# A change to a kernel

A Trainium2 kernel in raw Bass. Each change is traced through the code before it is run; then its result is given, and at the end why.

## The inputs

From the reference program:

~~~python
D_MODEL = 1024
BATCH = 1
SEQ = 256
DEPTH = 2
CHUNK = 128
N_SGU_GROUPS = 8
SGU_WIDTH = D_MODEL
SGU_GROUP = SGU_WIDTH // N_SGU_GROUPS
DIFF_HEAD_DIM = 64
N_DIFF_HEADS = D_MODEL // (2 * DIFF_HEAD_DIM)
DIFF_QK_WIDTH = N_DIFF_HEADS * 2 * DIFF_HEAD_DIM
DIFF_V_WIDTH = N_DIFF_HEADS * 2 * DIFF_HEAD_DIM
Q_BLOCK = 128
ROPE_THETA = 10000.0
N_BRANCH = 2
IN_WIDTH = 2 * SGU_WIDTH + 2 * DIFF_QK_WIDTH + DIFF_V_WIDTH + N_BRANCH * D_MODEL
SPLITS = [SGU_WIDTH, 2 * SGU_WIDTH, 2 * SGU_WIDTH + DIFF_QK_WIDTH,
          2 * SGU_WIDTH + 2 * DIFF_QK_WIDTH,
          2 * SGU_WIDTH + 2 * DIFF_QK_WIDTH + DIFF_V_WIDTH]
D_FF = 2816
ALPHA = (2.0 * DEPTH) ** 0.25
BETA = (8.0 * DEPTH) ** -0.25
LN_EPS = 1e-5
CHUNK_2 = 64
HEAD_DIM = 64
NORM_EPS = 1e-6
D_RWKV = D_MODEL // 2
N_RWKV_HEADS = D_RWKV // HEAD_DIM
D_CONV = D_MODEL // 2
CONV_WIDTH = 31
LORA_DECAY = 64
LORA_ICLR = 64
LORA_GATE = 128
GN_EPS = 1e-5 * HEAD_DIM
CONV_LN_EPS = 1e-5
N_C_LAYERS = DEPTH // 2
def setup_inputs(seed=0):
    out = dict(first_inputs(seed))
    for name, value in second_inputs(seed + 1).items():
        if name != "x":
            out[name + "_2"] = value
    return out
def setup_inputs(seed=0):
    import zlib
    import numpy as np
    out = dict(_drawn_inputs(seed))
    spreads = {}
    factors = {'gate_b': 8.0,
     'sgu_ln_g': 8.0,
     'sgu_ln_b': 8.0,
     'sgu_b': 8.0,
     'diff_ln_g': 8.0,
     'a_lnx_g_2': 4.812,
     'a_lnx_b_2': 3.525,
     'b_ln_g_2': 3.396,
     'b_ln_b_2': 3.613,
     'c_q_norm_g_2': 7.673,
     'c_k_norm_g_2': 8.0}
    for name, (base, spread) in spreads.items():
        noise = np.random.default_rng([zlib.crc32(name.encode()), seed]).standard_normal(out[name].shape)
        drawn = base * np.exp(spread * noise) if base else spread * noise
        out[name] = __import__('jax').numpy.asarray(drawn.astype(out[name].dtype))
    for name, factor in factors.items():
        out[name] = (out[name] * factor).astype(out[name].dtype)
    return out
~~~

## The kernel

This version passes the check below. Parts that the changes do not touch are left out, as marked.

~~~python
import math
from contextlib import ExitStack, contextmanager
import numpy as np
import concourse.bass as bass
import concourse.mybir as mybir
P = 128
T = 256
TB = T // P
D = 1024
KT = D // P
FF = 2816
STEP = 256
STEPS = FF // STEP
DEPTH = 2
HALF = 512
SLOTS = 6
UNIT = 2048
LN_EPS = 1e-5
RMS_EPS = 1e-6
ALPHA = (2.0 * DEPTH) ** 0.25
GROUPS = 8
DHEADS = 8
HD = 64
ROPE_THETA = 10000.0
NEG = -1e30
IN1 = 7168
COL_U, COL_Q, COL_V, COL_G = 0, 2048, 4096, 5120
RH = 8
LORA = 256
RW = 512
# ... lines 31 to 36 stand in the diff
DIFF_GENS = (11, 7)
class Counts:
    def __init__(self, engine, held):
        self.engine, self.held, self.loops = engine, held, []
        self.seen = {n: 1 for n in STARTED}
    def so_far(self, name):
        v = self.seen.get(name, 0)
        for i, per_pass in self.loops:
            if per_pass.get(name, 0):
                v = i * per_pass[name] + v
        return v
    def count(self, name, k=1):
        self.seen[name] = self.seen.get(name, 0) + k
    def next(self, name, k=1):
        self.count(name, k)
        return self.so_far(name)
    def hold(self):
        self.engine.sem_inc(self.held, 1)
    @contextmanager
    def loop(self, n, which):
        per_pass = PER_PASS.get(which, {})
        before = dict(self.seen)
        self.hold()
        with self.engine.Fori(0, n) as i:
            self.loops.append((i, per_pass))
            yield i
            self.loops.pop()
        grew = {k: v - before.get(k, 0) for k, v in self.seen.items() if v != before.get(k, 0)}
        assert grew == per_pass, (which, grew)
        for k, v in grew.items():
            self.seen[k] = before.get(k, 0) + n * v
PER_PASS = {
    "sp ffn": {"lo0": 1, "lo1": 1, "lo2": 1},
    "act ffn": {"ld0": 32, "used0": 1, "ld1": 32, "used1": 1, "ht_tr": 1, "ld2": 16, "used2": 1},
    "dve ffn": {"hi0": 1, "used0": 1, "lo0": 1, "hi1": 1, "used1": 1, "lo1": 1, "h_silu": 2, "ht_hi": 1, "hi2": 1, "used2": 1,
        "lo2": 1},
    "pe ffn": {"lo0": 1, "lo1": 1, "h_ready": 1, "ht_ready": 1, "lo2": 1},
}
USED = ("x", "w_in", "gate_b", "sgu_ln_g", "sgu_ln_b", "sgu_w", "sgu_b", "lam", "diff_ln_g", "w_branch", "w_out",
        "ffn_w1", "ffn_w3", "ffn_w2", "ln_g", "ln_b",
        "norm_gains_2", "ffn_w_gate_2", "ffn_w_up_2", "ffn_w_down_2", "a_w_in_2", "a_shift_mu_2",
        "a_decay_up_2", "a_decay_base_2", "a_iclr_up_2", "a_iclr_base_2", "a_gate_up_2", "a_k_k_2", "a_k_a_2",
        "a_r_k_2", "a_lnx_g_2", "a_lnx_b_2", "b_conv_w_2", "b_conv_b_2", "b_ln_g_2", "b_ln_b_2", "ab_w_out_2",
        "c_w_in_2", "c_forget_bias_2", "c_q_norm_g_2", "c_k_norm_g_2", "c_w_out_2")
def program(nc, a, out):
    f32, f32r, bf16 = mybir.dt.float32, mybir.dt.float32r, mybir.dt.bfloat16
    ACT = mybir.ActivationFunctionType
    ALU = mybir.AluOpType
    X = mybir.AxisListType.X
    ds = bass.ds
    ctx = ExitStack()
    ctx.enter_context(nc.allow_non_contiguous_dma("small parameters"))
    def sb(name, shape, dt=f32):
        return ctx.enter_context(nc.sbuf_tensor(name, shape, dt))
# ... lines 91 to 94 left out
    wh = [sb(f"wh{s}", [P, UNIT], f32r)[:, :] for s in range(4)]
# ... lines 96 to 103 left out
    hTh = [sb("hTh", [P, 2, T], f32r)]
    hTl = [sb("hTl", [P, 2, T], f32r)]
# ... lines 106 to 117 left out
    bank = [ctx.enter_context(nc.psum_tensor(f"bank{i}", [P, HALF], f32)) for i in range(8)]
    def part(at, *shape):
        n = int(np.prod(shape))
# ... lines 121 to 131 left out
    for s, (f_at, h_at, l_at) in enumerate(((4096, 6144, 8192), (0, 10240, 12288)), 4):
        wf.append(part(f_at, UNIT))
        wh.append(over(f"wh{s}", h_at, UNIT)[:, :])
        wl.append(over(f"wl{s}", l_at, UNIT)[:, :])
    hTh.append(over("hTh1", 2048, 2, T))
    hTl.append(over("hTl1", 2560, 2, T))
# ... lines 138 to 171 left out
    new("held", "start_ld", "const_ld", "warm", "zeros", "first_hi", "first_lo", "half", "pre_var", "pre_rstd")
# ... lines 173 to 181 left out
    new("sq", "x_new", "done", "head_var", "head_rstd", "c_ld", "sel_ready", "fsq", "fabs", "fln", "cumT_ready", "eT1_tr", "eT1_ready")
# ... lines 183 to 188 left out
    SEM = {n: ctx.enter_context(nc.semaphore(n)) for n in names}
# ... lines 190 to 210 left out
    convw = part(14848, 4, 32)
    conv_b = part(14336, RW)
    k_grams = [part(at, 4, 2, P) for at in (0, 1024, 4096, 5120)]
    b_grams = [part(at, 4, P) for at in (10240, 10752, 8192, 8704)]
    w_s = part(13312, TB, RW)
    u_s = part(2048, TB, RW)
    y_rwkv = part(6144, TB, RW)
    y_conv = part(7168, TB, RW)
    y_sq = part(9216, TB, RW)
    yflat = y[:, :, :].rearrange("p b n -> p (b n)")
    def two(t):
        return t.rearrange("p (b n) -> p b n", b=TB)
    lora_q, lora_p, lora_m = (two(yflat[:, j * 512:(j + 1) * 512]) for j in range(3))
    loraT = yflat[:, 1536:2048].rearrange("p (w t) -> p w t", w=2)
    gluT = yflat[:, 0:4 * (CONV - 1 + T)].rearrange("p (c t) -> p c t", c=4)
    conv_g = yflat[:, 1152:1152 + RW]
    lora_up = hid[:, :, :].rearrange("p b n -> p (b n)")
    gate_up = sil[:, :, :].rearrange("p b n -> p (b n)")
    lnx_g, lnx_b = lora_up, gate_up
    k_k, k_a = (nc.alloc_sbuf_tensor_at(f"row{j}", [P, RW], f32, offset=hT_at + 4 * RW * j)[:, :] for j in range(2))
    mu_v, r_k = k_k, k_a
    gflat = gains[:, :, :].rearrange("p a n -> p (a n)")
    pair_t, pair_m = gflat[:, 0:P], gflat[:, P:2 * P]
    merge_m = [pair_m] + [gflat[:, (2 + m) * P:(3 + m) * P] for m in range(6)]
    gram_m = gflat[:, 8 * P:10 * P].rearrange("p (w t) -> p w t", w=2)
    cum_in, cum_ex = gflat[:, 10 * P:11 * P], gflat[:, 11 * P:12 * P]
    tot_m = gflat[:, 12 * P:12 * P + 2]
    h_sum, h_rstd, bonus = (gflat[:, 1544 + 16 * j:1560 + 16 * j] for j in range(3))
    tot_s = gflat[:, 1592:1596]
    state = k_k.rearrange("p (q n) -> p q n", q=4)
    N_t, D_t, DT_t, Z_t = ([wf[s][:, g * HALF:(g + 1) * HALF].rearrange("p (a t) -> p a t", a=4) for g in range(4)]
                           for s in (0, 3, 2, 1))
    rows_T = [nc.alloc_sbuf_tensor_at(f"rows_T{b}", [P, 4, 4, P], f32, offset=xT_at + 4 * KT * T * b) for b in range(TB)]
    ROW_A, ROW_R, ROW_B, ROW_K = range(4)
    start_bank, first_dt, z_bank, fill_bank = (1, 3, 4, 5), (6, 7, 4, 5), (1, 3), (0, 2)
    FILLS = [(kind, 4 * b + n if kind == "key" else 2 * b + n) for b in range(TB) for kind, count in (("beta", 2), ("key", 4))
             for n in range(count)]
    def merge_group(i):
        return 2 * (i // 12) + i % 2
    def merge_level(i):
        return i % 12 // 2 + 1
    def heads(t):
        return t.rearrange("p (h n) -> p h n", n=HD)
    def per_head(t):
        return t.rearrange("p (h a) -> p h a", a=1).broadcast_to([P, RH, HD])
    def both(t):
        return t.rearrange("p (a n) -> p a n", a=1).broadcast_to([P, TB, t.shape[1]])
    def four(t):
        return t.rearrange("p (a n) -> p a n", a=1).broadcast_to([P, 4, P])
    fqkT = part(0, 2, 8, T)
    fval = part(4096, TB, D)
    fgate = part(6144, TB, D)
    fsq_k = [fgate[:, b, HALF:D] for b in range(TB)]
    sel = part(12288, FOX, P)
# ... lines 265 to 271 stand in the diff
    fabs = hid.rearrange("p b n -> p (b n)")[0:FOX, 0:T]
# ... lines 273 to 279 stand in the diff
        c = Counts(sp, SEM["held"])
        def load(s, *pieces):
            sp.wait_ge(SEM[f"lo{s}"], c.so_far(f"lo{s}"))
            c.count(f"lo{s}")
            for dst, src in pieces:
                sp.dma_start(dst, src).then_inc(SEM[f"ld{s}"], 16)
        def rows(w):
            return w.rearrange("(k p) n -> p k n", p=P)
        def up_unit(w1, w3, j, s, h):
            dst = wf[s].rearrange("p (k n) -> p k n", k=4)
            load(s, *((dst[:, :, m * STEP:(m + 1) * STEP],
                       rows(w)[:, 4 * h:4 * h + 4, ds(j * STEP, STEP)]) for m, w in enumerate((w1, w3))))
        def up(w1, w3, j, s):
            for h in range(2):
                up_unit(w1, w3, j, s + h, h)
        def down(w2, j, s=2):
            load(s, (wf[s].rearrange("p (k n) -> p k n", k=2), rows(w2[ds(j * STEP, STEP), :])))
        def half_panel(w, col, s, h):
            load(s, (wf[s].rearrange("p (k n) -> p k n", k=4), rows(w)[:, 4 * h:4 * h + 4, ds(col, HALF)]))
        def panel(w, col, pair):
            for h in range(2):
                half_panel(w, col, 2 * pair + h, h)
        def ffn(w1, w3, w2, led=False, next_led=False, first=False):
            if not led:
                up(w1, w3, 0, 4)
            if not next_led:
                up(w1, w3, 1, 0)
            down(w2, 0)
            if first:
                constants_in()
            down(w2, STEPS - 1, 3)
            with c.loop(STEPS - 2, "sp ffn") as j:
                up(w1, w3, j + 2, 0)
                down(w2, j + 1)
        def constants_in():
            for dst, src in ((mhalf[:, :], a["c_mhalf"]), (cs, a["c_rope"]), (tri, a["c_tri"]), (laminit, a["c_laminit"]),
                             (negm_f, a["c_negm"]), (identb_f, a["c_identb"])):
                sp.dma_start(dst, src).then_inc(SEM["const_ld"], 16)
        sp.dma_start(ident[:, :], a["c_ident"]).then_inc(SEM["start_ld"], 16)
        sp.dma_start(x[:, :, :], a["x"][0].rearrange("(b p) n -> p b n", p=P)).then_inc(SEM["start_ld"], 16)
        for n in STARTED:
            sp.sem_inc(SEM[n], 1)
        for l in range(DEPTH):
            w1, w3, w2 = (a[n][l] for n in ("ffn_w1", "ffn_w3", "ffn_w2"))
            w_in, w_br, w_out = (a[n][l] for n in ("w_in", "w_branch", "w_out"))
            ffn(w1[0], w3[0], w2[0], first=l == 0)
            for n, pair in enumerate((2, 0, 1, 0, 1, 0, 1, 0, 1, 0, 1, 0, 1)):
                panel(w_in, n * HALF, pair)
            panel(w_br[0], 0, 0)
            panel(w_in, 13 * HALF, 1)
            panel(w_br[0], HALF, 1)
            for p in range(2):
                panel(w_br[1], p * HALF, p)
            sp.wait_ge(SEM["hb_ready"], c.next("hb_ready", TB))
# ... lines 334 to 364 left out
        load(4, (wf[4][:, 0:KT * FOX].rearrange("p (k n) -> p k n", k=KT), rows(wc)[:, :, 4 * D:4 * D + FOX]))
        for col, pair in ((HALF, 0), (D + HALF, 1), (2 * D + HALF, 0), (3 * D, 0), (3 * D + HALF, 1)):
            panel(wc, col, pair)
# ... lines 368 to 376 left out
    def _(pool):
# ... lines 378 to 425 left out
        copy = pool.tensor_copy
# ... lines 427 to 448 left out
            pool.dma_start(dst, src).then_inc(SEM["ab_ld"], 16)
        pool.wait_ge(SEM["pool"], c.next("pool"))
        def shift(dst, src, got):
            pool.wait_ge(SEM["q_ready"], c.next("q_ready"))
            pool.dma_start(dst[1:P, :, :], src[0:P - 1, :, :]).then_inc(SEM[got], 16)
            pool.dma_start(dst[0:1, 1, :], src[P - 1:P, 0, :]).then_inc(SEM[got], 16)
        shift(lora_p, lora_q, "prev0_ld")
        for dst, src in ((gate_up, a["a_gate_up_2"][0]), (k_a, bcast_row(a["a_k_a_2"], RW)),
                         (iclr_base, bcast_row(a["a_iclr_base_2"], RW))):
            pool.dma_start(dst, src).then_inc(SEM["ab_ld"], 16)
        shift(kp, kq, "prev1_ld")
        for dst, src in ((convw_rows[0:31, :], a["b_conv_w_2"][0]), (convw_rows[31:32, :], a["b_conv_b_2"]),
                         (mu_r, bcast_row(mu[0:1, 0:RW], RW))):
            pool.dma_start(dst, src).then_inc(SEM["ab_ld"], 16)
        pool.wait_ge(SEM["kk_ready"], c.next("kk_ready"))
        pool.dma_start(mu_v, bcast_row(mu[0:1, 2 * RW:3 * RW], RW)).then_inc(SEM["late_ld"], 16)
        power(h_rstd, h_sum, 16, "head_var", "head_rstd")
        pool.wait_ge(SEM["k_new"], c.next("k_new"))
        pool.wait_ge(SEM["g_ready"], c.next("g_ready", TB))
        for dst, src in ((r_k, bcast_row(a["a_r_k_2"].rearrange("o h n -> o (h n)"), RW)),
                         (conv_g, bcast_row(a["b_ln_g_2"], RW)), (conv_b, bcast_row(a["b_ln_b_2"], RW)),
                         (lnx_g, bcast_row(a["a_lnx_g_2"], RW)), (lnx_b, bcast_row(a["a_lnx_b_2"], RW))):
            pool.dma_start(dst, src).then_inc(SEM["late_ld"], 16)
        shift(kp, kq, "prev0_ld")
        def product(dst, s0, s1, op=ALU.mult):
            pool.tensor_tensor(dst, s0, s1, op).then_inc(SEM["made"], 1)
            pool.wait_ge(SEM["made"], c.next("made"))
        shift(kp, kq, "prev1_ld")
        pool.wait_ge(SEM["late_ld"], c.next("late_ld", 16 * 6))
        pool.wait_ge(SEM["rk_ready"], c.next("rk_ready"))
        product(r_t, r_t, k_new)
        pool.tensor_tensor(r_t, r_t, both(r_k), ALU.mult).then_inc(SEM["rk_made"], 1)
        pool.wait_ge(SEM["bonus_done"], c.next("bonus_done"))
        for b in range(TB):
            product(heads(r_t[:, b, :]), heads(rv_t[:, b, :]), per_head(bonus[:, 8 * b:8 * b + 8]))
        product(r_t, r_t, both(lnx_b), ALU.add)
        product(r_t, r_t, g_t)
        pool.tensor_tensor(g_t, g_t, both(lnx_g), ALU.mult).then_inc(SEM["post_made"], 1)
        power(h_rstd[:, 0:8], h_sum[:, 0:8], 8, "head_var", "head_rstd")
        for b in range(TB):
            norm(b)
        power(h_rstd[:, 8:16], h_sum[:, 8:16], 8, "head_var", "head_rstd")
        pool.wait_ge(SEM["ya_ready"], c.next("ya_ready", TB))
        two_norms(0, 3, 0, 4)
        two_norms(0, 5, 1, 0)
        loads = [(fbias, a["c_forget_bias_2"].rearrange("o d -> d o")), (ones_c, a["c_ones"][0:FOX, 0:1])]
        for w, n in enumerate(("c_q_norm_g_2", "c_k_norm_g_2")):
            for m in range(2):
                loads.append((qk_gain[m * HD:(m + 1) * HD, w:w + 1], a[n].rearrange("o d -> d o")))
        for dst, src in loads:
            pool.dma_start(dst, src).then_inc(SEM["c_ld"], 16)
        two_norms(1, 1, 1, 2)
        def head_norms():
# ... lines 502 to 512 stand in the diff
        gains_load(g2[1, 5:6, :], g2[1, 5:6, :])
        for b in range(TB):
            norm(b)
    @block.scalar
    def _(act):
        c = Counts(act, SEM["held"])
        def prep(s, dmas=1):
            act.wait_ge(SEM[f"ld{s}"], c.next(f"ld{s}", 16 * dmas))
            act.wait_ge(SEM[f"used{s}"], c.so_far(f"used{s}"))
            c.count(f"used{s}")
            act.activation(wh[s], wf[s], ACT.Copy).then_inc(SEM[f"hi{s}"], 1)
        def take_x(b, banks=(6, 7)):
            for r in range(2):
                act.wait_ge(SEM["tr"], c.next("tr"))
                act.activation(xTh[:, 4 * r:4 * r + 4, b * P:(b + 1) * P],
                               bank[banks[r]][:, :].rearrange("p (k t) -> p k t", k=4), ACT.Copy).then_inc(SEM["xt_hi"], 1)
        def silu(b, bk):
            act.activation(sil[:, b, :], bank[bk][:, 0:STEP], ACT.Silu).then_inc(SEM["h_silu"], 1)
        def first_up(b, bk):
            act.wait_ge(SEM["up"], c.next("up"))
            silu(b, bk)
        def take_hidden(b, i):
            act.wait_ge(SEM["ht_tr"], c.next("ht_tr"))
            act.activation(hTh[i][:, :, b * P:(b + 1) * P],
                           bank[6][:, :].rearrange("p (k t) -> p k t", k=2)[:, :, b * P:(b + 1) * P], ACT.Copy)\
               .then_inc(SEM["ht_hi"], 1)
        def square_sum(b):
            if b == 0:
                act.wait_ge(SEM["half"], c.next("half"))
            else:
                act.wait_ge(SEM["used3"], c.so_far("used3"))
            for h in range(2):
                act.activation(y[:, b, h * HALF:(h + 1) * HALF], bank[2 * b + h][:, :], ACT.Square,
                               accum_out=ssq[:, 2 * b + h:2 * b + h + 1]).then_inc(SEM["sq"], 1)
        def new_square_sum(b):
            act.wait_ge(SEM["x_new"], c.next("x_new"))
            act.activation(y[:, b, :], x[:, b, :], ACT.Square, accum_out=ssq[:, 2 * b:2 * b + 1]).then_inc(SEM["sq"], 1)
        LN, RMS, LN_RMS = (False, False), (True, True), (False, True)
        def skewed_head(before):
            if before[0]:
                square_sum(1)
            prep(1, 2)
            prep(2)
            if before[1]:
                new_square_sum(1)
            first_up(0, 4)
            take_hidden(0, 1)
            first_up(0, 5)
            take_x(1)
            take_hidden(0, 0)
            act.wait_ge(SEM["used5"], c.so_far("used5"))
            silu(1, 4)
            take_hidden(1, 1)
# ... lines 566 to 571 left out
        def take_both(i):
            act.wait_ge(SEM["ht_tr"], c.next("ht_tr"))
            act.activation(hTh[i][:, :, :], bank[6][:, :].rearrange("p (k t) -> p k t", k=2), ACT.Copy)               .then_inc(SEM["ht_hi"], 1)
        def first_head():
# ... lines 576 to 581 left out
            act.activation(wh[4][:, 0:half], wf[4][:, 0:half], ACT.Copy).then_inc(SEM["first_hi"], 1)
            act.activation(wh[4][:, half:UNIT], wf[4][:, half:UNIT], ACT.Copy).then_inc(SEM["hi4"], 1)
# ... lines 584 to 599 left out
        def ffn(before, after):
# ... lines 601 to 605 left out
            with c.loop(STEPS - 3, "act ffn"):
# ... lines 607 to 612 left out
                act.activation(hTh[0][:, :, :], bank[6][:, :].rearrange("p (k t) -> p k t", k=2), ACT.Copy)\
# ... lines 614 to 659 left out
        def preps(pair):
            prep(2 * pair)
            prep(2 * pair + 1)
# ... lines 663 to 868 left out
        def norm_in(s, at, half, squares=fsq):
# ... lines 870 to 907 left out
        act.activation(wh[4][:, 0:KT * FOX], wf[4][:, 0:KT * FOX], ACT.Copy).then_inc(SEM["hi4"], 1)
# ... lines 909 to 965 left out
    def _(dve):
        c = Counts(dve, SEM["held"])
        def low(s):
# ... lines 969 to 971 left out
            dve.tensor_tensor(wl[s], wf[s], wh[s].bitcast(f32), ALU.subtract).then_inc(SEM[f"lo{s}"], 1)
        def lows(pair):
            low(2 * pair)
            low(2 * pair + 1)
        def settle(ins):
            ins.then_inc(SEM["dve"], 1)
            dve.wait_ge(SEM["dve"], c.next("dve"))
# ... lines 979 to 987 left out
        def take_hidden(b, i):
            dve.wait_ge(SEM["ht_hi"], c.next("ht_hi"))
            at = slice(b * P, (b + 1) * P)
            dve.tensor_tensor(hTl[i][:, :, at], bank[6][:, :].rearrange("p (k t) -> p k t", k=2)[:, :, at],
                              hTh[i][:, :, at].bitcast(f32), ALU.subtract).then_inc(SEM["ht_ready"], 1)
# ... lines 993 to 997 left out
        def moments(src, b):
            for h in range(2):
                ins = dve.bn_stats(stats[:, h, :], src[:, b, h * HALF:(h + 1) * HALF])
            settle(ins)
            c.hold()
            settle(dve.bn_aggr(mv[:, b, :], stats[:, :, :].rearrange("p a b -> p (a b)")))
            dve.tensor_scalar(ve[:, b:b + 1], mv[:, b, 1:2], LN_EPS, None, ALU.add).then_inc(SEM["var"], 1)
        def normalise(dst, src, gb, b, to):
            settle(dve.scalar_tensor_tensor(src[:, b, :], src[:, b, :], mv[:, b, 0:1], gb[:, 0, :], ALU.subtract, ALU.mult))
# ... lines 1007 to 1020 left out
        class LayerNorm:
            def __init__(self, then_rms=False):
                self.then_rms, self.last, self.to_rms = then_rms, False, then_rms
            def variance(self, b):
# ... lines 1025 to 1028 left out
                settle(ins)
# ... lines 1030 to 1039 left out
        class RmsNorm:
            def __init__(self, factor, last=False):
                self.factor, self.last, self.to_rms = factor, last, not last
            def variance(self, b):
# ... lines 1044 to 1046 left out
                settle(dve.tensor_tensor(ssq[:, 2 * b:2 * b + 1], ssq[:, 2 * b:2 * b + 1], ssq[:, 2 * b + 1:2 * b + 2], ALU.add))
                dve.tensor_scalar(ve[:, b:b + 1], ssq[:, 2 * b:2 * b + 1], 1.0 / (D * self.factor ** 2),
                                  RMS_EPS / self.factor ** 2, ALU.mult, ALU.add).then_inc(SEM["var"], 1)
            def scaled(self, b):
# ... lines 1051 to 1056 left out
                settle(ins)
# ... lines 1058 to 1064 left out
        def take_both(i):
            dve.wait_ge(SEM["ht_hi"], c.next("ht_hi"))
            dve.tensor_tensor(hTl[i][:, :, :], bank[6][:, :].rearrange("p (k t) -> p k t", k=2),
                              hTh[i][:, :, :].bitcast(f32), ALU.subtract).then_inc(SEM["ht_ready"], 1)
        def first_head(half):
# ... lines 1070 to 1072 left out
            dve.tensor_tensor(wl[4][:, 0:cols], wf[4][:, 0:cols], wh[4][:, 0:cols].bitcast(f32), ALU.subtract)\
# ... lines 1074 to 1077 left out
            dve.tensor_tensor(wl[4][:, cols:UNIT], wf[4][:, cols:UNIT], wh[4][:, cols:UNIT].bitcast(f32), ALU.subtract)\
# ... lines 1079 to 1117 left out
        def ffn(before, after, half, first=False):
# ... lines 1119 to 1123 left out
            with c.loop(STEPS - 3, "dve ffn"):
# ... lines 1125 to 1130 left out
                dve.tensor_tensor(hTl[0][:, :, :], bank[6][:, :].rearrange("p (k t) -> p k t", k=2),
                                  hTh[0][:, :, :].bitcast(f32), ALU.subtract).then_inc(SEM["ht_ready"], 1)
# ... lines 1133 to 1164 left out
        dve.memset(sil[:, 0, 0:P], 0.0).then_inc(SEM["zeros"], 1)
        for l in range(DEPTH):
# ... lines 1167 to 1186 left out
            settle(dve.tensor_tensor(lam4[:, :, 0, :], lam4[:, :, 0, :], lam4[:, :, 1, :], ALU.mult))
            dve.tensor_reduce(lam_c[:, 0:2], lam4[:, :, 0, :], X, ALU.add).then_inc(SEM["lam_s"], 1)
            for n in range(4):
                p, at = n % 2, 1 - n % 2
                dve.wait_ge(SEM[f"used{2 * at + 1}"], c.so_far(f"used{2 * at + 1}"))
                for b in range(TB):
                    src = bank[2 * b + at][:, :].rearrange("p (h m d) -> p h m d", m=2, d=HD // 2)
                    r2 = rope2.rearrange("p (h m d) -> p h m d", m=2, d=HD // 2)
                    cos = cs[:, 0:1, b, :].broadcast_to([P, 8, HD])
# ... lines 1196 to 1198 left out
                    for m in range(2):
                        ins = dve.tensor_tensor(r2[:, :, m, :], src[:, :, 1 - m, :],
                                                sin[:, :, m, :].broadcast_to([P, 8, HD // 2]), ALU.mult)
# ... lines 1202 to 1204 left out
                    else:
                        settle(ins)
# ... lines 1207 to 1210 left out
            settle(dve.tensor_tensor(lam_c[:, 2:3], lam_c[:, 1:2], lam_c[:, 0:1], ALU.subtract))
            settle(dve.tensor_tensor(lam_c[:, 2:3], lam_c[:, 2:3], laminit[:, l, 0:1], ALU.subtract))
            for r in range(2):
                dve.wait_ge(SEM["sgw_tr"], c.next("sgw_tr"))
                dve.tensor_tensor(sgu_wT[:, 4 * r:4 * r + 4, :], bank[4 + r][:, :].rearrange("p (g t) -> p g t", g=4),
                                  tri[:, :].rearrange("p (a t) -> p a t", a=1).broadcast_to([P, 4, P]), ALU.mult)\
# ... lines 1217 to 1237 left out
            def combine():
                dve.wait_ge(SEM["e_ready"], c.next("e_ready", 4))
                settle(dve.reciprocal(att[:, 8:12], att[:, 4:8]))
                settle(dve.tensor_scalar(att[:, 9:12:2], att[:, 9:12:2], lam_c[:, 2:3], None, ALU.mult))
                dve.tensor_scalar(e_t[:, 1, 0:P], e_t[:, 1, 0:P], att[:, 9:10], None, ALU.mult)
                settle(dve.tensor_scalar(e_t[:, 1, P:P + T], e_t[:, 1, P:P + T], att[:, 11:12], None, ALU.mult))
# ... lines 1244 to 1272 left out
            settle(dve.tensor_scalar(orstd, orstd, laminit[:, l, 1:2], None, ALU.mult))
            dve.wait_ge(SEM["o_out"], c.next("o_out", 8))
            yh = y[:, :, :].rearrange("p b (h e) -> p (b h) e", e=P)
            def heads_out(b):
                hs = slice(8 * b, 8 * b + 8)
                settle(dve.tensor_tensor(yh[:, hs, :], yh[:, hs, :],
                                         orstd[:, hs].rearrange("p (h a) -> p h a", a=1).broadcast_to([P, 8, P]), ALU.mult))
                dve.tensor_tensor(yh[:, hs, :], yh[:, hs, :], dgain.rearrange("p (a e) -> p a e", a=1).broadcast_to([P, 8, P]),
                                  ALU.mult).then_inc(SEM["hb_ready"], 1)
            def gate_out(br, p, b):
# ... lines 1283 to 1291 left out
                else:
                    settle(ins)
# ... lines 1294 to 1336 left out
        def unmixed(dst, mu, at, s=None):
# ... lines 1338 to 1355 left out
        settle(mixed_in(k_new, kp, "prev1_ld"))
# ... lines 1357 to 1360 left out
        settle(dve.tensor_reduce(h_sum, kq.rearrange("p b (h n) -> p (b h) n", n=HD), X, ALU.add))
# ... lines 1362 to 1372 left out
        settle(dve.tensor_tensor(kk_h, kk_h, h_rstd.rearrange("p (h a) -> p h a", a=1).broadcast_to([P, 16, HD]), ALU.mult))
# ... lines 1374 to 1384 left out
        settle(dve.scalar_tensor_tensor(kq, beta, -1.0, both(k_a), ALU.add, ALU.mult))
# ... lines 1386 to 1390 left out
        settle(dve.scalar_tensor_tensor(beta, beta, -1.0, kappa, ALU.mult, ALU.mult))
# ... lines 1392 to 1397 left out
        settle(mixed_in(r_t, kp, "prev0_ld"))
# ... lines 1399 to 1431 left out
        def take_gram(f):
# ... lines 1433 to 1435 left out
            if kind == "key":
                dve.tensor_tensor(k_grams[n // 2][:, 2 * (n % 2):2 * (n % 2) + 2, :, :],
                                  o.rearrange("p (a w t) -> p a w t", a=2, w=2),
                                  gram_m.rearrange("p (a w) t -> p a w t", a=1).broadcast_to([P, 2, 2, P]), ALU.mult)\
# ... lines 1440 to 1443 left out
        def centred(b):
            dve.wait_ge(SEM["y_mm"], c.next("y_mm"))
            s, o = h_sum[:, 8 * b:8 * b + 8], bank[2 + b][:, :]
            settle(dve.tensor_reduce(s, heads(o), X, ALU.add))
            settle(dve.tensor_scalar(s, s, -1.0 / HD, None, ALU.mult))
            dve.tensor_tensor(heads(y_rwkv[:, b, :]), heads(o), per_head(s), ALU.add).then_inc(SEM["yc_ready"], 1)
        def first_state():
# ... lines 1451 to 1454 left out
            for o in range(2):
                f = slice(o * HD, (o + 1) * HD)
                ins = dve.scalar_tensor_tensor(state[f, :, f], bank[0][f, 0:256].rearrange("p (q n) -> p q n", q=4),
                                               1.0 / small_scale, tot_s[f, :].rearrange("p (q a) -> p q a", a=1).broadcast_to([HD, 4, HD]),
# ... lines 1459 to 1489 left out
        def spread(b):
            dve.wait_ge(SEM["yc_sq"], c.next("yc_sq"))
            s = h_sum[:, 8 * b:8 * b + 8]
            settle(dve.tensor_reduce(s, heads(y_sq[:, b, :]), X, ALU.add))
            dve.tensor_scalar(s, s, 1.0 / HD, GN_EPS, ALU.mult, ALU.add).then_inc(SEM["head_var"], 1)
        def gated_y(b):
            t = y_rwkv[:, b, :]
            dve.wait_ge(SEM["head_rstd"], c.next("head_rstd"))
            settle(dve.tensor_tensor(heads(t), heads(t), per_head(h_rstd[:, 8 * b:8 * b + 8]), ALU.mult))
            settle(dve.tensor_tensor(t, t, g_t[:, b, :], ALU.mult))
            dve.tensor_tensor(t, t, r_t[:, b, :], ALU.add).then_inc(SEM["ya_ready"], 1)
        def conv_stats(b):
            settle(dve.bn_stats(stats[:, 0, :], bank[6 + b][:, :]))
            c.hold()
            settle(dve.bn_aggr(mv[:, b, :], stats[:, 0, :]))
            dve.tensor_scalar(ve[:, b:b + 1], mv[:, b, 1:2], LN_EPS, None, ALU.add).then_inc(SEM["var"], 1)
            settle(dve.scalar_tensor_tensor(y_conv[:, b, :], bank[6 + b][:, :], mv[:, b, 0:1], conv_g, ALU.subtract, ALU.mult))
# ... lines 1507 to 1540 left out
        def head_squares(squares=fsq):
            for b in range(TB):
                dve.wait_ge(SEM["fsq"], c.next("fsq"))
                settle(dve.tensor_reduce(fss[:, b, :], squares[b].rearrange("p (h d) -> p h d", d=HD), X, ALU.add))
                dve.tensor_scalar(fss[:, b, :], fss[:, b, :], 1.0 / HD, RMS_EPS, ALU.mult, ALU.add).then_inc(SEM["head_var"], 1)
        def scale_heads(half):
            for b in range(TB):
                dve.wait_ge(SEM["head_rstd"], c.next("head_rstd"))
                t = y[:, b, half * HALF:(half + 1) * HALF].rearrange("p (h d) -> p h d", d=HD)
                dve.tensor_tensor(t, t, frs[:, b, :].rearrange("p (h a) -> p h a", a=1).broadcast_to([P, 8, HD]), ALU.mult)\
                   .then_inc(SEM["rope"], 1)
        def norm_heads(half):
            head_squares()
            scale_heads(half)
        def half_x(b, r, bk):
            dve.wait_ge(SEM["xt_hi"], c.next("xt_hi"))
            at = slice(4 * r, 4 * r + 4), slice(b * P, (b + 1) * P)
            dve.tensor_tensor(xTl[:, at[0], at[1]], bank[bk][:, :].rearrange("p (k t) -> p k t", k=4),
                              xTh[:, at[0], at[1]].bitcast(f32), ALU.subtract).then_inc(SEM["xt_ready"], 1)
        def maxima(h):
            q = h % 2
            dve.wait_ge(SEM[f"s_ready{q}"], c.next(f"s_ready{q}"))
            for j in range(4):
                at = slice(0, P) if j < 2 else slice(P, P + T)
                ins = dve.tensor_reduce(fatt[q][:, j:j + 1], bank[score_banks[q][j % 2]][:, at], X, ALU.max, negate=True)
            ins.then_inc(SEM["smax"], 1)
        def inverses(h):
            dve.wait_ge(SEM["e_ready"], c.next("e_ready", 4))
            settle(dve.reciprocal(fatt[h % 2][:, 8:12], fatt[h % 2][:, 4:8]))
        def take_turned():
            dve.wait_ge(SEM["eT1_tr"], c.next("eT1_tr"))
            dve.tensor_copy(feT[:, 1, :, :], bank[7][:, 0:384].rearrange("p (k t) -> p k t", k=3)).then_inc(SEM["eT1_ready"], 1)
        def take_output(h):
            dve.wait_ge(SEM["o_ready"], c.next("o_ready"))
            dve.tensor_tensor(y[:, :, h * P:(h + 1) * P].rearrange("p b (m e) -> p b m e", m=2),
                              bank[6][:, 0:T].rearrange("p (b m e) -> p b m e", b=TB, m=2),
                              fatt[h % 2][:, 8:12].rearrange("p (b m a) -> p b m a", b=TB, a=1).broadcast_to([P, TB, 2, HD]),
                              ALU.mult).then_inc(SEM["o_out"], 1)
            c.count("o_out")
        def gate_outputs(half):
            dve.wait_ge(SEM["gen0"], c.next("gen0"))
            dve.wait_ge(SEM["o_out"], c.so_far("o_out"))
            at = slice(half * HALF, (half + 1) * HALF)
            for b in range(TB):
                dve.tensor_tensor(y[:, b, at], y[:, b, at], fgate[:, b, at], ALU.mult).then_inc(SEM["hb_ready"], 1)
        head_squares()
        c.count("gen1")
        dve.wait_ge(SEM["hi4"], c.next("hi4"))
        c.count("used4")
        at = slice(0, KT * FOX)
        dve.tensor_tensor(wl[4][:, at], wf[4][:, at], wh[4][:, at].bitcast(f32), ALU.subtract).then_inc(SEM["lo4"], 1)
        scale_heads(0)
        head_squares(fsq_k)
        scale_heads(1)
        c.count("gen0")
        dve.wait_ge(SEM["c_ld"], c.next("c_ld", 16 * 7))
        settle(dve.tensor_scalar(qk_gain[:, 0:1], qk_gain[:, 0:1], HD ** -0.5, None, ALU.mult))
        dve.wait_ge(SEM["used4"], c.so_far("used4"))
        dve.tensor_scalar(flog, bank[1][0:FOX, 0:T], fbias, None, ALU.add).then_inc(SEM["gen1"], 1)
        dve.wait_ge(SEM["gen1"], c.next("gen1"))
        dve.scalar_tensor_tensor(fabs, flog, -1.0, flog, ALU.mult, ALU.max).then_inc(SEM["fabs"], 1)
        lows(0)
# ... lines 1603 to 1608 stand in the diff
        c.count("gen0")
        lows(1)
        maxima(0)
        low(0)
        inverses(0)
        c.count("gen0")
        norm_heads(1)
        maxima(1)
        take_turned()
        low(1)
        inverses(1)
        take_output(0)
        maxima(2)
        take_turned()
        low(2)
        inverses(2)
        take_output(1)
        c.count("gen0")
        norm_heads(1)
        maxima(3)
        take_turned()
        low(3)
        low(0)
        inverses(3)
        take_output(2)
        c.count("gen0")
        maxima(4)
        take_turned()
        low(1)
        inverses(4)
        take_output(3)
        maxima(5)
        take_turned()
        low(0)
        inverses(5)
        take_output(4)
        maxima(6)
        take_turned()
        gate_outputs(0)
        low(1)
        inverses(6)
        take_output(5)
        maxima(7)
        take_turned()
        low(2)
        inverses(7)
        take_output(6)
        half_x(0, 0, 4)
        half_x(1, 0, 5)
        take_turned()
        take_output(7)
        gate_outputs(1)
        low(3)
        half_x(0, 1, 7)
# ... lines 1663 to 1676 left out
    def _(pe):
# ... lines 1678 to 1682 left out
        def tile(s, k, q, b, o):
            r = slice(q * HALF, (q + 1) * HALF)
            t = slice(b * P, (b + 1) * P)
            return three(o, xTh[:, k, t], xTl[:, k, t], wh[s][:, r], wl[s][:, r], k == 0, k == KT - 1)
        def unit(s, h, b, o, tiles=(0, 1, 2, 3)):
# ... lines 1688 to 1700 left out
        def free(at, taken=True):
# ... lines 1702 to 1706 left out
        def panel(pair, at):
            free(at)
            for h in range(2):
                whole_unit(2 * pair + h, h, outs(at))
# ... lines 1711 to 1726 left out
        def down(s, i, b, ks, first=False, last=False):
            t = slice(b * P, (b + 1) * P)
            for k in ks:
                for n in range(2):
                    r = slice(k * D + n * HALF, k * D + (n + 1) * HALF)
                    ins = three(bank[2 * b + n][:, :], hTh[i][:, k, t], hTl[i][:, k, t], wh[s][:, r], wl[s][:, r],
# ... lines 1733 to 1863 left out
        pe.wait_ge(SEM["zeros"], c.next("zeros"))
# ... lines 1865 to 2013 left out
        for k in range(KT):
            for b in range(TB):
                t = slice(b * P, (b + 1) * P)
                r = slice(k * 256, (k + 1) * 256)
                ins = three(bank[2 * b][:, 0:256], xTh[:, k, t], xTl[:, k, t], wh[0][:, r], wl[0][:, r], k == 0, k == KT - 1)
# ... lines 2019 to 2027 left out
        for at, m in ((6, cum_in), (4, cum_ex)):
# ... lines 2029 to 2045 left out
        def turn_rows(g, pair, bk):
            for i in range(2):
                q = 2 * (g % 2) + i
                for w, t in enumerate(pair):
# ... lines 2050 to 2194 left out
        def turn_half(src, bk):
            for q in range(4):
                ins = pe.transpose(bank[bk][:, q * P:(q + 1) * P], src[:, q * P:(q + 1) * P], ident[:, :])
            ins.then_inc(SEM["tr"], 1)
        def part_unit(s, h, b, bk, start, stop):
            if b == 0:
                pe.wait_ge(SEM[f"lo{s}"], c.next(f"lo{s}"))
            t = slice(b * P, (b + 1) * P)
            for q in range(4):
                k = 4 * h + q
                r = slice(q * HALF, (q + 1) * HALF)
                ins = three(bank[bk][:, :], xTh[:, k, t], xTl[:, k, t], wh[s][:, r], wl[s][:, r], start and q == 0, stop and q == 3)
            if b:
                ins.then_inc(SEM[f"used{s}"], 1)
            return ins
        busy(14, 1, ident[:, :])
        pe.wait_ge(SEM["yb_ready"], c.next("yb_ready"))
        turn_half(y_conv[:, 0, :], 6)
        busy(4, 1, ident[:, :])
        pe.wait_ge(SEM["ya_ready"], c.next("ya_ready"))
        turn_half(y_rwkv[:, 0, :], 4)
        x_in()
        part_unit(1, 1, 0, 0, True, False)
        pe.wait_ge(SEM["yb_ready"], c.next("yb_ready"))
        turn_half(y_conv[:, 1, :], 7)
        part_unit(2, 1, 0, 1, True, False)
        pe.wait_ge(SEM["ya_ready"], c.next("ya_ready"))
        turn_half(y_rwkv[:, 1, :], 5)
        x_in()
        x_in()
        part_unit(0, 0, 0, 0, False, True)
        part_unit(3, 0, 0, 1, False, True).then_inc(SEM["half"], 1)
        part_unit(1, 1, 1, 2, True, False)
        pe.wait_ge(SEM["yc_ready"], c.next("yc_ready", TB))
        part_unit(2, 1, 1, 3, True, False)
        x_in()
        part_unit(0, 0, 1, 2, False, True)
        turn(0, y, "x_ready")
        part_unit(3, 0, 1, 3, False, True)
        ffn(y, "x_ready", y)
        ffn(y, "x_ready", y)
        into_mixer(y)
        def turn_heads(half, banks=(6, 7)):
            for b in range(TB):
                pe.wait_ge(SEM["rope"], c.next("rope"))
                for q in range(4):
                    ins = pe.transpose(bank[banks[b]][:, q * P:(q + 1) * P],
                                       y[:, b, half * HALF + q * P:half * HALF + (q + 1) * P], ident[:, :])
                ins.then_inc(SEM["rope_tr"], 1)
        def heads_in():
            pe.wait_ge(SEM["qk_ready"], c.next("qk_ready", 2))
        def scores(h):
            q = h % 2
            for at, t, n in ((0, slice(0, P), P), (P, slice(P, T), T)):
# ... lines 2249 to 2256 stand in the diff
                for m in range(2):
                    ins = pe.matmul(o[m][:, n - P:n], identb, negm, start=False, stop=True)
            ins.then_inc(SEM[f"s_ready{q}"], 1)
        def turn_pairs():
            pe.wait_ge(SEM["e_ready"], c.next("e_ready", 4))
            pe.wait_ge(SEM["o_out"], c.so_far("o_out"))
            c.count("o_out")
            for m, bk, to in ((1, 7, "eT1_tr"), (0, 6, "a_tr")):
                for j in range(3):
                    ins = pe.transpose(bank[bk][:, j * P:(j + 1) * P], fe_t[:, m, j * P:(j + 1) * P], ident[:, :])
                ins.then_inc(SEM[to], 1)
        def outputs(h):
            pe.wait_ge(SEM["aT_ready"], c.next("aT_ready"))
            pe.wait_ge(SEM["eT1_ready"], c.next("eT1_ready"))
            for b in range(TB):
                for m in range(2):
                    o = bank[6][:, (2 * b + m) * HD:(2 * b + m + 1) * HD]
                    for j in range(b + 1):
                        ins = pe.matmul(o, feT[:, m, b + j, :], fval[:, j, h * P + m * HD:h * P + (m + 1) * HD],
                                        start=(j == 0), stop=(j == b))
            ins.then_inc(SEM["o_ready"], 1)
        def half_turn(b, r, bk):
            pe.wait_ge(SEM["hb_ready"], c.next("hb_ready"))
            for q in range(4):
                k = 4 * r + q
                ins = pe.transpose(bank[bk][:, q * P:(q + 1) * P], y[:, b, k * P:(k + 1) * P], ident[:, :])
            ins.then_inc(SEM["tr"], 1)
        free(1)
        pe.wait_ge(SEM["lo4"], c.next("lo4"))
        for k in range(KT):
            r = slice(k * FOX, (k + 1) * FOX)
            ins = three(bank[1][0:FOX, 0:T], wh[4][:, r], wl[4][:, r], xTh[:, k, :], xTl[:, k, :], k == 0, k == KT - 1)
        ins.then_inc(SEM["used4"], 1)
        free(0)
        whole_unit(2, 0, outs(0))
        turn_heads(0)
        whole_unit(3, 1, outs(0))
        heads_in()
        turn_heads(1)
        pe.wait_ge(SEM["gen1"], c.so_far("gen1"))
        free(0)
        whole_unit(0, 0, outs(0))
        heads_in()
        pe.wait_ge(SEM["cumT_ready"], c.next("cumT_ready"))
        pe.wait_ge(SEM["sel_ready"], c.next("sel_ready"))
        scores(0)
        whole_unit(1, 1, outs(0))
        scores(1)
        turn_pairs()
        free(0)
        whole_unit(2, 0, outs(0))
        outputs(0)
        scores(2)
# ... lines 2310 to 2328 left out
        turn_pairs()
        whole_unit(1, 1, outs(0))
        outputs(4)
        scores(6)
        turn_pairs()
        free(0)
        whole_unit(2, 0, outs(0))
        outputs(5)
        scores(7)
        turn_pairs()
        whole_unit(3, 1, outs(0))
        outputs(6)
        half_turn(0, 0, 4)
        half_turn(1, 0, 5)
        turn_pairs()
        x_in()
        unit(0, 0, 0, bank[1][:, :])
        outputs(7)
        free(0, False)
        unit(2, 0, 0, bank[0][:, :])
        half_turn(0, 1, 7)
        half_turn(1, 1, 6)
        for _ in range(2):
            x_in()
        unit(1, 1, 0, bank[1][:, :])
        unit(3, 1, 0, bank[0][:, :]).then_inc(SEM["half"], 1)
        x_in()
        unit(0, 0, 1, bank[3][:, :])
        unit(2, 0, 1, bank[2][:, :])
        unit(1, 1, 1, bank[3][:, :])
        turn(0, y, "x_ready")
        unit(3, 1, 1, bank[2][:, :])
        ffn(y, "x_ready", None)
    ctx.close()
def constants():
    f = np.float32
    def bf16(t):
        return (t.astype(f).view(np.uint32) >> 16).astype(np.uint16).view(f)
    pos = np.arange(T, dtype=f)
    inv = (f(ROPE_THETA) ** (-np.arange(0, HD, 2, dtype=f) / f(HD))).astype(f)
    ang = pos[:, None] * inv[None, :]
    cos, sin = np.cos(ang).astype(f), np.sin(ang).astype(f)
    rope = np.stack([np.concatenate([cos, cos], 1), np.concatenate([-sin, sin], 1)])
    r = np.arange(P)
    lam = np.array([0.8 - 0.6 * math.exp(-0.3 * l) for l in range(DEPTH)])
    before, up_to = r[:, None] < r[None, :], r[:, None] <= r[None, :]
    first = r[:, None] < HD
    masks = []
    for m in range(7):
        n = 1 << m
        merged = (r[:, None] // (2 * n) == r[None, :] // (2 * n)) & (r[:, None] // n % 2 == 1) & (r[None, :] // n % 2 == 0)
        masks.append((merged | (r[:, None] == r[None, :])).astype(f))
    masks = [masks[0].T] + masks + [2.0 ** 40 * before, 2.0 ** 40 * up_to, up_to.astype(f) - first, before.astype(f) - first,
# ... lines 2382 to 2388 stand in the diff
        "c_rope": np.ascontiguousarray(rope.reshape(2, TB, P, HD).transpose(2, 0, 1, 3)),
        "c_tri": (r[:, None] <= r[None, :]).astype(f),
        "c_laminit": np.ascontiguousarray(np.broadcast_to(np.stack([lam, 1 - lam], 1).astype(f), (P, DEPTH, 2))),
        "c_negm": bf16(np.concatenate([np.zeros((P, P)), np.where(r[None, :] <= r[:, None], 0, NEG)], 1)),
        "c_identb": bf16(np.eye(P)),
    }
def kernel(**inputs):
    import concourse.bacc as bacc
    from concourse.bass_utils import run_bass_kernel_spmd
    nc = bacc.Bacc("TRN2", target_bir_lowering=False, num_devices=1)
    arrays = {n: np.ascontiguousarray(v) for n, v in inputs.items() if n in USED}
    arrays.update(constants())
    f32 = mybir.dt.float32
    a = {n: nc.dram_tensor(f"in_{n}", v.shape, f32, kind="ExternalInput").ap() for n, v in arrays.items()}
    out = nc.dram_tensor("out", (1, T, D), f32, kind="ExternalOutput").ap()
    program(nc, a, out)
    got = run_bass_kernel_spmd(nc, [{f"in_{n}": v for n, v in arrays.items()}], core_ids=[0])
    return got.results[0]["out"]
~~~

## The check

Each version is built for the chip and then run in the instruction-level simulator with its race detector on. The run must end, and the outputs must be finite and agree with the reference within bounds. A version can fail by a data race, a semaphore race, a deadlock, NaN or inf, wrong values, a read of memory that it has not written, or a refusal by the build. The simulator fills memory that was never written with NaN and refuses most reads of bytes that still belong to an earlier tile.

## Change 1, to the kernel above

~~~diff
--- before.py
+++ after.py
@@ -31,6 +31,7 @@
 CONV = 31
 GN_EPS = 1e-5 * HD
 FOX = 16
+SEL = 48
 DECAY = -math.exp(-0.5)
 STARTED = [f"{n}{s}" for n in ("lo", "used") for s in range(SLOTS)] + [
     "gen0", "gen1", "s_ready0", "s_ready1", "a_ready", "a_tr", "o_out"]
@@ -265,7 +266,8 @@
     fe_t = part(12288, 2, 384)
     feT = part(13056, 2, 3, P)
     fatt = [part(13824 + 16 * q, 16) for q in range(2)]
-    cumh, cuml = hTh[0][0:FOX, 0, :], hTl[0][0:FOX, 0, :]
+    cum = hTh[0][0:SEL, 0, :]
+    cumh, cuml = hTh[0][0:FOX, 0, :], hTh[0][SEL - FOX:SEL, 0, :]
     fbias = part(14368, 1)[0:FOX, :]
     ones_c = part(14400, 1)[0:FOX, :]
     flog = part(14576, T)[0:FOX, :]
@@ -273,7 +275,7 @@
     qk_gain = part(14448, 2)
     fss = part(14832, TB, 8)
     frs = part(14848, TB, 8)
-    selr = wh[5][0:FOX, :].rearrange("p (a t) -> p a t", a=FOX)
+    selr = wh[5][0:SEL, :].rearrange("p (a t) -> p a t", a=FOX)
     fsq = (rope1, rope2)
     @block.sync
     def _(sp):
@@ -502,11 +504,11 @@
             for b in range(TB):
                 power(frs[:, b, :], fss[:, b, :], 8, "head_var", "head_rstd")
         pool.wait_ge(SEM["used5"], c.next("used5", 3))
-        pool.dma_start(sel[0:FOX, :, :], a["c_sel"]).then_inc(SEM["c_ld"], 16)
+        pool.dma_start(sel[0:SEL, :, :], a["c_sel"]).then_inc(SEM["c_ld"], 16)
         head_norms()
         head_norms()
         pool.wait_ge(SEM["c_ld"], c.next("c_ld", 16 * 7))
-        copy(selr, sel[0:FOX, :, :]).then_inc(SEM["sel_ready"], 1)
+        copy(selr, sel[0:SEL, :, :]).then_inc(SEM["sel_ready"], 1)
         head_norms()
         head_norms()
         two_norms(1, 3, 1, 4)
@@ -1603,6 +1605,7 @@
         dve.wait_ge(SEM["fln"], c.next("fln"))
         settle(dve.scalar_tensor_tensor(flog, flog, 0.0, fabs, ALU.min, ALU.subtract))
         settle(dve.tensor_tensor_scan(fabs, ones_c.broadcast_to([FOX, T]), flog, 0.0, ALU.mult, ALU.add))
+        settle(dve.memset(cum.bitcast(f32), 0.0))
         settle(dve.tensor_scalar(cumh, fabs, -1.0, None, ALU.mult))
         dve.scalar_tensor_tensor(cuml, fabs, -1.0, cumh.bitcast(f32), ALU.mult, ALU.subtract)\
            .then_inc(SEM["cumT_ready"], 1)
@@ -2249,8 +2252,7 @@
                 o = [bank[score_banks[q][m]][:, at:at + n] for m in range(2)]
                 for m in range(2):
                     pair = selr[:, 2 * h + m, :]
-                    pe.matmul(o[m], pair, cumh[:, 0:n], start=True, stop=False)
-                    pe.matmul(o[m], pair, cuml[:, 0:n], start=False, stop=False)
+                    pe.matmul(o[m], pair, cum[:, 0:n], start=True, stop=False)
                 for m in range(2):
                     f = slice(m * HD, (m + 1) * HD)
                     pe.matmul(o[m], fqkT[f, 0, h, t], fqkT[f, 1, h, 0:n], start=False, stop=False)
@@ -2382,7 +2384,8 @@
                                     ~first, first]
     return {
         "c_masks": np.concatenate([np.asarray(m, f) for m in masks], 1),
-        "c_sel": np.broadcast_to(np.eye(FOX, dtype=f)[:, :, None], (FOX, FOX, P)).copy(),
+        "c_sel": np.broadcast_to(np.concatenate([np.eye(FOX, dtype=f), np.zeros((SEL - 2 * FOX, FOX), f), np.eye(FOX, dtype=f)])
+                                 [:, :, None], (SEL, FOX, P)).copy(),
         "c_ones": np.ones((P, P), f),
         "c_ident": np.eye(P, dtype=f),
         "c_mhalf": np.concatenate([np.full((P, P), -0.5, f), np.full((P, 1), HD ** -0.5, f)], 1),
~~~

### Trace

1. The hunks, in order.
- `SEL = 48`: a new constant; `SEL - FOX` = 32.
- `cum = hTh[0][0:SEL, 0, :]`, [48, 256] f32r. `cumh` stays at partitions 0:16 of `hTh[0]`. `cuml` moves from `hTl[0][0:16]` to `hTh[0][32:48]`.
- `selr` grows from `wh[5][0:16]` to `wh[5][0:48]`, still [., 16, 128].
- Pool: the `c_sel` DMA and the `copy` cover 48 partitions. `c_ld` and `sel_ready` counts are untouched.
- DVE: a new `settle(dve.memset(cum.bitcast(f32), 0.0))` before the writes of `cumh` and `cuml`; one more `dve` increment.
- PE `scores`: two K=16 matmuls become one K=48 matmul with `start=True`, into `bank[score_banks[q][m]]`.
- `c_sel` becomes [48, 16, 128]: identity, 16 zero rows, identity.

2. The arithmetic. The matmul computes `pair.T @ cum[:, 0:n]`, with `pair = selr[:, 2*h+m, :]` of shape [48, 128]. For h=0, m=0, column 0 of the stacked matrix has ones in rows 0 and 32, so each output row is `cum[0] + cum[32]` = `cumh[0] + cuml[0]`. For h=3, m=1, index 7 gives rows 7 and 39. For h=7, m=1, index 15 gives rows 15 and 47, the last row of `cum`. Rows 16:32 meet zero weights. Zero times NaN would still be NaN, so those rows need finite data, and the memset covers 0:48 with 0.0. The sum equals the old two-matmul sum.

3. Accumulation flags. Per `m`, the old pair was `start=True` then `start=False`; now one `start=True` opens the group. The `fqkT` matmul and the `identb, negm` matmul with `stop=True` follow without `start`. With `at` = 0, n = 128 and then `at` = 128, n = 256, the first group in the bank is finished before the second `start=True` clears the bits, and only bits are cleared, not data (the Trainium skill, "PSUM — Partial Sum Buffer"). The output covers all 128 partitions, so all four quadrants are cleared. The removed matmul carried no wait and no increment.

4. Row tiles on one bank. Two writes from different row tiles into one bank can collide. For bank `o[1]` the `fqkT` matmul uses rows 64:128, and the selector matmul into `o[1]` uses rows 0:48, issued two instructions earlier with the `o[0]` `fqkT` matmul (rows 0:64) between. Before the change the selector used rows 0:16, also disjoint from 64:128, with the same instruction between. The widened operand still lies inside 0:64, where the in-between matmul sits, so no new pairing of row ranges on one bank appears. How the detector models tile size for K=48 cannot be read from the printed lines.

5. Does the memset race with earlier users of `hTh[0]`? It now writes partitions 16:48 of `hTh[0][:, 0, :]`, last read by the PE `down` matmuls of the preceding `ffn` and written by ACT. Before the memset DVE has executed `dve.wait_ge(SEM["used4"], c.so_far("used4"))`, met by `ins.then_inc(SEM["used4"], 1)` on the forget matmuls, issued after that `ffn`. Matmuls complete in program order, so every `down` read is finished. The ACT writes preceded those reads through `ht_hi` and `ht_ready`. The `used4` wait closes it for all 48 partitions. The aliases `k_k`, `k_a` and `state` at `hT_at` belong to the earlier RWKV mixer, two `ffn` calls back.

6. Order inside DVE. Scan, memset, `cumh` write and `cuml` write: the memset is settled, so the write to `cumh` follows its completion; `cumh` is settled before `cuml` reads it. `settle` counts through `c.next("dve")` outside any `c.loop`, so `PER_PASS` is unaffected. `cumT_ready` rises on the last write, and PE has `pe.wait_ge(SEM["cumT_ready"], c.next("cumT_ready"))` before `scores(0)`. All three writes are complete by then.

7. Operands of the `cuml` instruction. Inputs `fabs` (partitions 0:16 of `hid`) and `cumh` (0:16) start in the same quadrant, so neither the two-input hang nor NCC_IBIR297 applies; that check compares SBUF inputs (the Trainium skill, "VectorE: DVE Perf Modes"). The output starts at partition 32, a quadrant start, with 16 partitions. The same page's held rule tracks the output's start quadrant apart from the inputs', so an output in another quadrant is a described form. The output bytes (32:48) do not overlap the input bytes (0:16).

8. The memset through `bitcast(f32)` on an f32r tensor. Partitions 16:32 are then read by an f32r matmul with an f32-typed memset as their last writer. Could the build refuse an unrounded producer for an f32r operand? The Trainium skill does not say. The value 0.0 is exact under any rounding. The kernel is built with `target_bir_lowering=False`, and no printed line holds such a check. This stays an open possibility of H, not a shown fault. The memset covers 48 partitions from partition 0, 4-byte elements, in SBUF, which is legal for DVE.

9. Placement of `sel` and `selr`. `sel = part(12288, FOX, P)` spans elements 12288 to 14336, which is `l_at` = 12288 of slot 5, so it aliases `wl[5]`; `selr` is `wh[5]` at 10240 to 12288. Both exist on all 128 partitions, so no space is added. PE reads of slot 5 are closed by `pool.wait_ge(SEM["used5"], c.next("used5", 3))`, which is independent of partitions. `fe_t` (12288 to 13056), `feT` (13056 to 13824) and `fatt` (13824 to 13856) overlap `sel` on all partitions. Their writers follow `s_ready` or later steps: `maxima` waits on `s_ready{q}`, which follows `scores(0)`, which follows `pe.wait_ge(SEM["sel_ready"], ...)`, raised on completion of the copy. `fbias` at 14368, `ones_c` at 14400 and `qk_gain` at 14448 lie above 14336; `fgate` ends at 8192. Nothing else printed occupies 10240 to 12288 during this mixer.

10. Pool DMA and copy. The DMA moves [48, 16, 128] f32 to f32: 48 partitions, divisible by 16, with contiguous rows of 8 KiB. It still adds 16 to `c_ld`; the loads are 2 + 4 + 1 = 7, matching `16 * 7` on both waits. The copy waits for that full count, reads and writes the same partitions 0:48 (cores 0 to 2, each its own 16), so no cross-core read arises. The matmul operands `pair` and `cum` both start at partition 0 with K = 48 ≤ 128.

11. Later writers. The next ACT write to `hTh[0]` is in the final `ffn`, behind `ht_tr`, a PE increment issued after `scores(7)`. Slot 5 is refilled after the scores, in FOX-section lines that are partly left out; waits cover whole instructions, not partitions, so the widening adds no exposure.

12. Weighing. No race, deadlock or wrong value follows from the printed lines, and every row of `cum` and `selr` is written before its first read. The residual risks are refusals: the f32-typed memset feeding an f32r matmul, then the output at partition 32. The riskiest new access is the memset over partitions 16:48 of `hTh[0]`, closed by the DVE wait on `used4`, with the PE read closed by `cumT_ready`. The version is expected to pass.

Verdict before the run: it passes the check (chance of passing: 77 in 100).

### Result

The version failed with a data race.

~~~text
PsumBankConflict: PSUM bank conflict (core 0): PE WRITE(bank5) and the earlier PE WRITE(bank5) both use PSUM bank 5, partitions 0-31, and nothing orders them: the earlier instruction is PE instruction #9552 and engine PE is only synchronized with PE instructions through #9526. PSUM collision: two Tensor Engine matmuls from different row tiles (stationary operands at SBUF partitions 0 and 64, tiling mode 64x128) write the same PSUM bank quadrant (partitions 0-127 and 0-127) without ordering. The PE array runs different row tiles of one tiling mode concurrently; on trn2 this is NRT error 1004 (PSUM_COLLISION) at 4 or more fp32 columns per matmul and silently wrong sums at 1-2 columns.
Prior Instruction I-12007 :  PE Matmult out=[dt.float32@bank5_set:[[512, 128], [1, 128]]] in=[dt.float32r@hTh_set:[[512, 48], [1, 128]], dt.float32r@wh5_51_set+128:[[2048, 48], [1, 128]]] start_tensor_calc=True stop_tensor_calc=False tile_size=(64, 128) tile_position=(0, 0) 
Current Instruction I-12009 :  PE Matmult out=[dt.float32@bank5_set:[[512, 128], [1, 128]]] in=[dt.float32@arena_set+985088:[[15360, 64], [1, 128]], dt.float32@arena_set+983040:[[15360, 64], [1, 128]]] start_tensor_calc=False stop_tensor_calc=False tile_size=(64, 128) tile_position=(64, 0) 
~~~

## Trying a fix

Prior I-12007 is the merged selector matmul: its `wh5` offset 128 is `selr` index 1, so h=0, m=1, in the pass with `at` = 0. It has K=48 and `tile_size=(64, 128)` at row 0. Current I-12009 is the `fqkT` matmul for m=1: 983040 = 64 * 15360, partition 64, the same mode at row 64. Both write bank5; only `o[0]`'s `fqkT` matmul stands between, and queue order does not order two row tiles. Step 4 compared row ranges, not modes. The merge with `SEL = 48` set this off; the old K=16 matmuls fit a 32-row tile. One cure is for the selector to leave the 64-row mode. K above 64 takes the whole array, as the `identb` matmul does. `SEL = 80` puts `cuml` at partition 64 and keeps one matmul. The second pass is mended too.

~~~diff
--- before.py
+++ after.py
@@ -32,5 +32,5 @@
 GN_EPS = 1e-5 * HD
 FOX = 16
-SEL = 48
+SEL = 80
 DECAY = -math.exp(-0.5)
 STARTED = [f"{n}{s}" for n in ("lo", "used") for s in range(SLOTS)] + [
~~~

With K=80 the selector should run in 128-row mode, so no two row tiles of one mode meet on a score bank; the full-height `identb` matmul already shares those banks with `fqkT`. `c_sel` becomes 16 + 48 + 16 = 80 rows, and the memset covers rows 16:64. The wider operands keep the same waits and column ranges. The remaining risks are a conflict reported between modes and the output at partition 64; both look small. Chance of passing: 90 in 100.

The patched version passed the check.

The pass confirms that the one-line patch clears the bank conflict and that no later fault shows in the check; the patched version was not run on a chip. It cures the fault: the selector matmul spans more than 64 rows, so it is no longer a 64-row tile beside `fqkT`'s. The single matmul stays, and no wait is added. The price is 32 more zero rows in `cum`, `selr` and `c_sel`.

## Why change 1 failed

The Trainium skill, "PSUM — Partial Sum Buffer", gives the deciding rule: TensorE writes from different row tiles of one tiling mode into one bank quadrant collide unless something orders them, and software must supply that order.

The `fqkT` line also stands in the passing kernel. What protected it there was the height of its neighbours: the selector matmuls had 16 rows, likely a 32-row tile and so another mode. No run prints that size.

The skill reports error 1004 on trn2 for such a pair at 4 or more fp32 columns, and these matmuls write 128 or 256.

The trace in hindsight. Step 4 reached the right pair and closed it wrongly: "The widened operand still lies inside 0:64 ... so no new pairing of row ranges on one bank appears." It leaned on the old selector rows being disjoint from 64:128 as well and never asked what had protected them. The array is addressed in 32-row strips: 16 rows fit one, while 48 need two, as do the 64 rows of `f = slice(m * HD, (m + 1) * HD)`. The step also noted the in-between `o[0]` matmul, but no wait backs it as protection.

Step 12's "No race ... follows from the printed lines" is therefore false. So is its choice of the memset as the riskiest new access: the 48-row matmul into the score banks was. Its feared refusals did not come. The failing version was built with the f32-typed memset and the output at partition 32, and the patched version passed with the memset and the output at partition 64. The counts in steps 2, 9 and 10 recount correctly.

To carry over. When a change alters a matmul's contraction size, round it up to its row-tile size and list the other matmuls into the same PSUM bank and quadrant, not only the neighbouring ones. Where one has the same tile size but operands in another row tile, and nothing orders the two, add a wait, move one output to another bank or quadrant, or give one matmul another tile size, as the full-height tile does here.
